# Ordering of the expert-row gathers on the GpSimd queue in the MoE expert loop

A Trainium2 kernel in raw Bass, reviewed for correctness before it was run.

## The reference

~~~python
import math
import jax, jax.numpy as jnp
from jax import lax
import numpy as np
D_MODEL = 1024
BATCH = 1
SEQ = 128
DEPTH = 2
DEC_BATCH = 1
DEC_SEQ = 256
PAST_LEN = 128
GRID_W = 64
N_EVEN = (DEPTH + 1) // 2
N_ODD = DEPTH // 2
N_MOD = 6
EPS = 1e-6
SSD_HEADDIM = 64
SSD_HEADS = D_MODEL // SSD_HEADDIM
D_SSD = SSD_HEADS * SSD_HEADDIM
SSD_GROUPS = 4
SSD_STATE = 128
SSD_CHUNK = 128
CONV_W = 5
CONV_CH = D_SSD + 2 * SSD_GROUPS * SSD_STATE
D_SGU = D_MODEL
SGU_GROUPS = 4
SGU_GDIM = D_SGU // SGU_GROUPS
SGU_CHUNK = 128
IN_COLS = D_SSD + CONV_CH + 2 * SSD_HEADS + 2 * D_SGU
MLA_HEADS = 8
Q_RANK = 384
KV_RANK = 256
QK_NOPE = 128
QK_ROPE = 64
V_HEAD = 128
QK_DIM = QK_NOPE + QK_ROPE
ROPE_AXIS = QK_ROPE // 2
ROPE_THETA = 10000.0
Q_BLOCK = 128
D_FF = 2816
N_EXPERTS = 8
TOP_K = 2
MOE_BLOCK = 128
kernel_name = 'hybrid_ssd_sgu_mla_dit_step'
def rms_norm(x):
    xf = x.astype(jnp.float32)
    return (xf * lax.rsqrt(jnp.mean(xf * xf, axis=-1, keepdims=True) + EPS)).astype(x.dtype)
def modulate(x, shift, scale):
    return rms_norm(x) * (1 + scale) + shift
def decay_matrix(cs):
    t = cs.shape[-1]
    lower = jnp.tril(jnp.ones((t, t), dtype=bool))
    return jnp.exp(jnp.where(lower, cs[..., :, None] - cs[..., None, :], -jnp.inf))
def ssd_scan(x, dt, a, bm, cm, init_state):
    f32 = jnp.float32
    b, l, h, p = x.shape
    nc = l // SSD_CHUNK
    hpg = h // SSD_GROUPS
    xc = (x.astype(f32) * dt[..., None]).reshape(b, nc, SSD_CHUNK, h, p)
    ac = jnp.moveaxis((dt * a).reshape(b, nc, SSD_CHUNK, h), 3, 1)
    a_cs = jnp.cumsum(ac, axis=-1)
    bc = bm.astype(f32).reshape(b, nc, SSD_CHUNK, SSD_GROUPS, SSD_STATE)
    cc = cm.astype(f32).reshape(b, nc, SSD_CHUNK, SSD_GROUPS, SSD_STATE)
    cb = jnp.repeat(jnp.einsum('bclgn,bcsgn->bcgls', cc, bc), hpg, axis=2)
    y_diag = jnp.einsum('bchls,bhcls,bcshp->bclhp', cb, decay_matrix(a_cs), xc)
    b_h = jnp.repeat(bc, hpg, axis=3)
    c_h = jnp.repeat(cc, hpg, axis=3)
    decay_to_end = jnp.exp(a_cs[..., -1:] - a_cs)
    chunk_states = jnp.einsum('bclhn,bhcl,bclhp->bchpn', b_h, decay_to_end, xc)
    chunk_states = jnp.concatenate([init_state.astype(f32)[:, None], chunk_states], axis=1)
    chunk_cs = jnp.cumsum(jnp.pad(a_cs[..., -1], ((0, 0), (0, 0), (1, 0))), axis=-1)
    states = jnp.einsum('bhzc,bchpn->bzhpn', decay_matrix(chunk_cs), chunk_states)
    y_off = jnp.einsum('bclhn,bchpn,bhcl->bclhp', c_h, states[:, :-1], jnp.exp(a_cs))
    y = (y_diag + y_off).reshape(b, l, h, p).astype(x.dtype)
    return y, states[:, -1].astype(init_state.dtype)
def centred_dwconv(x, w, bias):
    k = w.shape[0]
    pad = k // 2
    l = x.shape[1]
    xp = jnp.pad(x, ((0, 0), (pad, pad), (0, 0)))
    return sum(xp[:, i:i + l] * w[i] for i in range(k)) + bias
def spatial_gating(u, v, sgu_norm, w_sp, b_sp):
    b, l, _ = v.shape
    nc = l // SGU_CHUNK
    vb = (rms_norm(v) * sgu_norm).reshape(b, nc, SGU_CHUNK, SGU_GROUPS, SGU_GDIM)
    sv = jnp.einsum('gts,bcsgd->bctgd', w_sp, vb) + b_sp.T[:, :, None]
    return u * sv.reshape(b, l, D_SGU)
def ssd_sgu_mixer(h, init_state, w_in, conv_w, conv_b, dt_bias, a_log, d_skip, ssd_norm,
                  sgu_norm, w_sp, b_sp, w_out):
    b, l, _ = h.shape
    i1 = D_SSD
    i2 = i1 + CONV_CH
    i3 = i2 + 2 * SSD_HEADS
    i4 = i3 + D_SGU
    z, xbc, dt_raw, u, v = jnp.split(h @ w_in, [i1, i2, i3, i4], axis=-1)
    xbc = jax.nn.silu(centred_dwconv(xbc, conv_w, conv_b))
    xs, bm, cm = jnp.split(xbc, [D_SSD, D_SSD + SSD_GROUPS * SSD_STATE], axis=-1)
    xs = xs.reshape(b, l, SSD_HEADS, SSD_HEADDIM)
    bm = bm.reshape(b, l, SSD_GROUPS, SSD_STATE)
    cm = cm.reshape(b, l, SSD_GROUPS, SSD_STATE)
    dt = jax.nn.softplus(dt_raw.astype(jnp.float32).reshape(b, l, 2, SSD_HEADS) + dt_bias.astype(jnp.float32))
    a = -jnp.exp(a_log.astype(jnp.float32))
    y_f, s_f = ssd_scan(xs, dt[:, :, 0], a[0], bm, cm, init_state[:, 0])
    y_b, s_b = ssd_scan(xs[:, ::-1], dt[:, ::-1, 1], a[1], bm[:, ::-1], cm[:, ::-1], init_state[:, 1])
    y = y_f + y_b[:, ::-1] + xs * d_skip[:, None]
    y = rms_norm(y.reshape(b, l, D_SSD) * jax.nn.silu(z)) * ssd_norm
    y_sgu = spatial_gating(u, v, sgu_norm, w_sp, b_sp)
    out = jnp.concatenate([y, y_sgu], axis=-1) @ w_out
    return out, jnp.stack([s_f, s_b], axis=1)
def rope_rotate(x, ang):
    m = ang.shape[-1]
    cos = jnp.cos(ang)[:, None, :].astype(x.dtype)
    sin = jnp.sin(ang)[:, None, :].astype(x.dtype)
    x1, x2 = x[..., :m], x[..., m:]
    return jnp.concatenate([x1 * cos - x2 * sin, x1 * sin + x2 * cos], axis=-1)
def axial_rope(x):
    l = x.shape[1]
    rows = l // GRID_W
    row = jnp.repeat(jnp.arange(rows), GRID_W).astype(jnp.float32)
    col = jnp.tile(jnp.arange(GRID_W), rows).astype(jnp.float32)
    inv = ROPE_THETA ** (-jnp.arange(0, ROPE_AXIS, 2, dtype=jnp.float32) / ROPE_AXIS)
    xr = x[..., QK_NOPE:QK_NOPE + ROPE_AXIS]
    xc = x[..., QK_NOPE + ROPE_AXIS:]
    return jnp.concatenate([x[..., :QK_NOPE], rope_rotate(xr, row[:, None] * inv),
                            rope_rotate(xc, col[:, None] * inv)], axis=-1)
def mla_queries(h, w_dq, q_a_norm, w_uq, q_norm):
    b, l, _ = h.shape
    q = (rms_norm(h @ w_dq) * q_a_norm) @ w_uq
    return rms_norm(q.reshape(b, l, MLA_HEADS, QK_DIM)) * q_norm
def mla_compress_kv(h, w_dkv, kv_a_norm):
    kv_a = h @ w_dkv
    return rms_norm(kv_a[..., :KV_RANK]) * kv_a_norm, kv_a[..., KV_RANK:]
def mla_expand_kv(c_kv, k_pe, w_ukv, k_norm):
    b, l, _ = c_kv.shape
    kv = (c_kv @ w_ukv).reshape(b, l, MLA_HEADS, QK_NOPE + V_HEAD)
    k = jnp.concatenate([kv[..., :QK_NOPE],
                         jnp.broadcast_to(k_pe[:, :, None, :], (b, l, MLA_HEADS, QK_ROPE))], axis=-1)
    return rms_norm(k) * k_norm, kv[..., QK_NOPE:]
def attention(q, k, v):
    b, lq, h, dh = q.shape
    nb = lq // Q_BLOCK
    qb = jnp.moveaxis(q.reshape(b, nb, Q_BLOCK, h, dh), 1, 0)
    scale = dh ** -0.5
    def one_block(qi):
        s = jnp.einsum('bqhd,bkhd->bhqk', qi, k, preferred_element_type=jnp.float32) * scale
        p = jax.nn.softmax(s, axis=-1).astype(v.dtype)
        return jnp.einsum('bhqk,bkhd->bqhd', p, v)
    o = lax.map(one_block, qb)
    return jnp.moveaxis(o, 0, 1).reshape(b, lq, h, v.shape[-1])
def mla_output(o, w_o):
    b, l = o.shape[:2]
    return o.reshape(b, l, MLA_HEADS * V_HEAD) @ w_o
def swiglu(h, wg, wu, wd):
    return (jax.nn.silu(h @ wg) * (h @ wu)) @ wd
def moe_swiglu(h, w_router, wg, wu, wd):
    shp = h.shape
    t = h.reshape(-1, shp[-1])
    n_tok = t.shape[0]
    logits = jnp.einsum('td,de->te', t, w_router, preferred_element_type=jnp.float32)
    top_logit, top_e = lax.top_k(logits, TOP_K)
    gates = jax.nn.softmax(top_logit, axis=-1)
    n_assign = n_tok * TOP_K
    flat_e = top_e.reshape(-1)
    order = jnp.argsort(flat_e)
    e_sorted = flat_e[order]
    tok_sorted = order // TOP_K
    gate_sorted = gates.reshape(-1)[order]
    counts = jnp.bincount(flat_e, length=N_EXPERTS)
    padded = (counts + MOE_BLOCK - 1) // MOE_BLOCK * MOE_BLOCK
    pad_end = jnp.cumsum(padded)
    pad_start = pad_end - padded
    start = jnp.cumsum(counts) - counts
    dest = pad_start[e_sorted] + (jnp.arange(n_assign) - start[e_sorted])
    n_rows = -(-n_assign // MOE_BLOCK) * MOE_BLOCK + N_EXPERTS * MOE_BLOCK
    n_blocks = n_rows // MOE_BLOCK
    buf = jnp.zeros((n_rows, shp[-1]), t.dtype).at[dest].set(t[tok_sorted])
    block_e = jnp.minimum(jnp.searchsorted(pad_end, jnp.arange(n_blocks) * MOE_BLOCK, side='right'),
                          N_EXPERTS - 1)
    def expert_block(args):
        xb, e = args
        return (jax.nn.silu(xb @ wg[e]) * (xb @ wu[e])) @ wd[e]
    out = lax.map(expert_block, (buf.reshape(n_blocks, MOE_BLOCK, shp[-1]), block_e)).reshape(n_rows, shp[-1])
    y = jnp.zeros_like(t).at[tok_sorted].add(out[dest] * gate_sorted[:, None].astype(t.dtype))
    return y.reshape(shp)
def setup_inputs(seed: int = 0) -> dict:
    key = jax.random.key(seed)
    ks = iter(jax.random.split(key, 48))
    f32 = jnp.float32
    def nrm(shape, scale):
        return jax.random.normal(next(ks), shape, f32) * scale
    def gain(shape):
        return 1.0 + nrm(shape, 0.02)
    dt0 = jnp.exp(jax.random.uniform(next(ks), (N_EVEN, 2, SSD_HEADS), f32,
                                     minval=math.log(1e-3), maxval=math.log(1e-1)))
    dt_bias = dt0 + jnp.log(-jnp.expm1(-dt0))
    a_log = jnp.log(jax.random.uniform(next(ks), (N_EVEN, 2, SSD_HEADS), f32, minval=1.0, maxval=16.0))
    return {
        'x_prompt': nrm((BATCH, SEQ, D_MODEL), 1.0),
        'x_sample': nrm((DEC_BATCH, DEC_SEQ, D_MODEL), 1.0),
        'c': nrm((DEC_BATCH, D_MODEL), 1.0),
        'state_ssm': nrm((DEC_BATCH, N_EVEN, 2, SSD_HEADS, SSD_HEADDIM, SSD_STATE), 0.5),
        'cache_ckv': nrm((DEC_BATCH, N_ODD, PAST_LEN, KV_RANK), 1.0),
        'cache_kpe': nrm((DEC_BATCH, N_ODD, PAST_LEN, QK_ROPE), 1.0),
        'c_ctx': nrm((D_MODEL,), 1.0),
        'w_mod': nrm((DEPTH, D_MODEL, N_MOD * D_MODEL), 0.5 * D_MODEL ** -0.5),
        'b_mod': nrm((DEPTH, N_MOD * D_MODEL), 0.02),
        'w_in': nrm((N_EVEN, D_MODEL, IN_COLS), D_MODEL ** -0.5),
        'conv_w': nrm((N_EVEN, CONV_W, CONV_CH), CONV_W ** -0.5),
        'conv_b': nrm((N_EVEN, CONV_CH), 0.02),
        'dt_bias': dt_bias,
        'a_log': a_log,
        'd_skip': gain((N_EVEN, SSD_HEADS)),
        'ssd_norm': gain((N_EVEN, D_SSD)),
        'sgu_norm': gain((N_EVEN, D_SGU)),
        'w_sp': nrm((N_EVEN, SGU_GROUPS, SGU_CHUNK, SGU_CHUNK), SGU_CHUNK ** -0.5),
        'b_sp': gain((N_EVEN, SGU_GROUPS, SGU_CHUNK)),
        'w_out': nrm((N_EVEN, D_SSD + D_SGU, D_MODEL), (D_SSD + D_SGU) ** -0.5),
        'ffn_w_gate': nrm((N_EVEN, D_MODEL, D_FF), D_MODEL ** -0.5),
        'ffn_w_up': nrm((N_EVEN, D_MODEL, D_FF), D_MODEL ** -0.5),
        'ffn_w_down': nrm((N_EVEN, D_FF, D_MODEL), D_FF ** -0.5),
        'w_dq': nrm((N_ODD, D_MODEL, Q_RANK), D_MODEL ** -0.5),
        'q_a_norm': gain((N_ODD, Q_RANK)),
        'w_uq': nrm((N_ODD, Q_RANK, MLA_HEADS * QK_DIM), Q_RANK ** -0.5),
        'w_dkv': nrm((N_ODD, D_MODEL, KV_RANK + QK_ROPE), D_MODEL ** -0.5),
        'kv_a_norm': gain((N_ODD, KV_RANK)),
        'w_ukv': nrm((N_ODD, KV_RANK, MLA_HEADS * (QK_NOPE + V_HEAD)), KV_RANK ** -0.5),
        'q_norm': gain((N_ODD, QK_DIM)),
        'k_norm': gain((N_ODD, QK_DIM)),
        'w_o': nrm((N_ODD, MLA_HEADS * V_HEAD, D_MODEL), (MLA_HEADS * V_HEAD) ** -0.5),
        'router': nrm((N_ODD, D_MODEL, N_EXPERTS), D_MODEL ** -0.5),
        'moe_w_gate': nrm((N_ODD, N_EXPERTS, D_MODEL, D_FF), D_MODEL ** -0.5),
        'moe_w_up': nrm((N_ODD, N_EXPERTS, D_MODEL, D_FF), D_MODEL ** -0.5),
        'moe_w_down': nrm((N_ODD, N_EXPERTS, D_FF, D_MODEL), D_FF ** -0.5),
    }
def reference(x_prompt, x_sample, c, state_ssm, cache_ckv, cache_kpe, c_ctx, w_mod, b_mod,
              w_in, conv_w, conv_b, dt_bias, a_log, d_skip, ssd_norm, sgu_norm, w_sp, b_sp, w_out,
              ffn_w_gate, ffn_w_up, ffn_w_down,
              w_dq, q_a_norm, w_uq, w_dkv, kv_a_norm, w_ukv, q_norm, k_norm, w_o,
              router, moe_w_gate, moe_w_up, moe_w_down):
    xp, xs = x_prompt, x_sample
    silu_ctx = jax.nn.silu(c_ctx)
    silu_c = jax.nn.silu(c)
    new_ssm, new_ckv, new_kpe = [], [], []
    for i in range(DEPTH):
        j = i // 2
        mp = jnp.split(silu_ctx @ w_mod[i] + b_mod[i], N_MOD, axis=-1)
        ms = jnp.split((silu_c @ w_mod[i] + b_mod[i])[:, None, :], N_MOD, axis=-1)
        hp = modulate(xp, mp[0], mp[1])
        hs = modulate(xs, ms[0], ms[1])
        if i % 2 == 0:
            mix = (w_in[j], conv_w[j], conv_b[j], dt_bias[j], a_log[j], d_skip[j], ssd_norm[j],
                   sgu_norm[j], w_sp[j], b_sp[j], w_out[j])
            zero_state = jnp.zeros((xp.shape[0], 2, SSD_HEADS, SSD_HEADDIM, SSD_STATE), xp.dtype)
            op, ctx_state = ssd_sgu_mixer(hp, zero_state, *mix)
            os_, _ = ssd_sgu_mixer(hs, state_ssm[:, j], *mix)
            new_ssm.append(ctx_state)
        else:
            qp = mla_queries(hp, w_dq[j], q_a_norm[j], w_uq[j], q_norm[j])
            ckv_p, kpe_p = mla_compress_kv(hp, w_dkv[j], kv_a_norm[j])
            kp, vp = mla_expand_kv(ckv_p, kpe_p, w_ukv[j], k_norm[j])
            op = mla_output(attention(qp, kp, vp), w_o[j])
            new_ckv.append(ckv_p)
            new_kpe.append(kpe_p)
            qs = axial_rope(mla_queries(hs, w_dq[j], q_a_norm[j], w_uq[j], q_norm[j]))
            ckv_s, kpe_s = mla_compress_kv(hs, w_dkv[j], kv_a_norm[j])
            ks_, vs_ = mla_expand_kv(ckv_s, kpe_s, w_ukv[j], k_norm[j])
            kc, vc = mla_expand_kv(cache_ckv[:, j], cache_kpe[:, j], w_ukv[j], k_norm[j])
            os_ = mla_output(attention(qs, jnp.concatenate([kc, axial_rope(ks_)], axis=1),
                                       jnp.concatenate([vc, vs_], axis=1)), w_o[j])
        xp = xp + mp[2] * op
        xs = xs + ms[2] * os_
        hp = modulate(xp, mp[3], mp[4])
        hs = modulate(xs, ms[3], ms[4])
        if i % 2 == 0:
            fp = swiglu(hp, ffn_w_gate[j], ffn_w_up[j], ffn_w_down[j])
            fs = swiglu(hs, ffn_w_gate[j], ffn_w_up[j], ffn_w_down[j])
        else:
            fp = moe_swiglu(hp, router[j], moe_w_gate[j], moe_w_up[j], moe_w_down[j])
            fs = moe_swiglu(hs, router[j], moe_w_gate[j], moe_w_up[j], moe_w_down[j])
        xp = xp + mp[5] * fp
        xs = xs + ms[5] * fs
    new_state_ssm = jnp.stack(new_ssm, axis=1)
    new_cache_ckv = jnp.stack(new_ckv, axis=1)
    new_cache_kpe = jnp.stack(new_kpe, axis=1)
    return (xp, xs, new_state_ssm, new_cache_ckv, new_cache_kpe)
_drawn_inputs = setup_inputs
def setup_inputs(seed=0):
    import zlib
    import numpy as np
    out = dict(_drawn_inputs(seed))
    spreads = {}
    factors = {'cache_ckv': 2.901,
     'cache_kpe': 6.518,
     'd_skip': 8.0,
     'ssd_norm': 8.0,
     'sgu_norm': 8.0,
     'b_sp': 8.0,
     'q_a_norm': 8.0,
     'kv_a_norm': 2.783,
     'q_norm': 8.0,
     'k_norm': 8.0}
    for name, (base, spread) in spreads.items():
        noise = np.random.default_rng([zlib.crc32(name.encode()), seed]).standard_normal(out[name].shape)
        drawn = base * np.exp(spread * noise) if base else spread * noise
        out[name] = __import__('jax').numpy.asarray(drawn.astype(out[name].dtype))
    for name, factor in factors.items():
        out[name] = (out[name] * factor).astype(out[name].dtype)
    return out
~~~

## The kernel before

This version failed with a data race:

~~~text
RaceCondition: Single-core race (core 0)
WRITE(HTXN) without proper synchronization with prior op WRITE(HTXN) that updates xrow_loaded2 to 16, but this WRITE only waited on xrow_loaded2 >= 0. Both are SDMA packets (numbered per (queue, engine) ring, over the whole run, in the order their producers registered them): prior is packets on SWDGE queue 0 (qPoolDynamic) engines 0,1,2,3,4,5,6,7,8,9,10,11,12,13,14,15 (#7 on engine 0); current is packets on SWDGE queue 0 (qPoolDynamic) engines 0,1,2,3,4,5,6,7,8,9,10,11,12,13,14,15 (#10 on engine 0): same ring (engine 0), but no packet from #7 up to (not including) #10 carries DMB or WB, and a  [cut]
Prior Instruction I-40578 :  PL DMACopy out=[dt.float32@HTXN_set+5120:[[6144, 128], [1, 1024]]] in=[dt.float32@expert_rows_set:[[1024, 768], [1, 1024]], dt.int32@idx_set+22:[[80, 128], [1, 1]], R[Pool_val_767_40576]] queue=qPoolDynamic mode=Copy oob_is_err=False cce_op=AluOpType.bypass single_packet=False ant_dge_precooked=False  update:S[xrow_loaded2]+=16
Current Instruction I-40593 :  PL DMACopy out=[dt.float32@HTXN_set+5120:[[6144, 128], [1, 1024]]] in=[dt.float32@expert_rows_set:[[1024, 768], [1, 1024]], dt.int32@idx_set+23:[[80, 128], [1, 1]], R[Pool_val_767_40591]] queue=qPoolDynamic mode=Copy oob_is_err=False cce_op=AluOpType.bypass single_packet=False ant_dge_precooked=False  update:S[xrow_loaded2]+=16
Prior Instruction Traceback:
  File 
~~~

Parts that the change does not touch are left out, as marked.

~~~python
from contextlib import ExitStack
import numpy as np
import concourse.bass as bass
from concourse import mybir
F32 = mybir.dt.float32
I32 = mybir.dt.int32
U32 = mybir.dt.uint32
ACT = mybir.ActivationFunctionType
ALU = mybir.AluOpType
AXX = mybir.AxisListType.X
P = 128
D = 1024
KT = D // P
NT = 3
TOK = NT * P
LAT = 2 * P
EPS = 1e-6
NMOD = 6 * KT
HEADS, HD, GROUPS, STATE = 16, 64, 4, 128
HPG = HEADS // GROUPS
CCT = 16
CW = 5
PAD = CW // 2
RAW = PAD + P + PAD + LAT + PAD
CVW = RAW - 2 * PAD
TOK0 = [0, P + PAD, 2 * P + PAD]
SGRP, SGD = 4, 256
MH, QR, KVR, NOPE, ROPE, VH = 8, 384, 256, 128, 64, 128
QK = NOPE + ROPE
KTILES = 4
FF = 2816
FT = FF // P
NDN = FT // 2
NE = 8
GRID_W = 64
RING = 4
SLOT = 4096
BANKS = 8
NEG = -1e30
WIDTHS = [64, 96, 128, 160, 192, 256, 384]
PIECES = [[(0, 64)], [(0, 96)], [(0, 128)], [(0, 96), (96, 64)], [(0, 128), (128, 64)],
          [(0, 128), (128, 128)], [(0, 128), (128, 128), (256, 128)]]
NPIECE = 3
MRING = 11
MSLOT = 2048
HC = 5
ROWS = 2 * TOK
NOROW = 16384.0
YWRITES = 5
GU = [(2 * j, 2) for j in range(10)] + [(20, 1), (21, 1)]
GU_LAST = [f0 + n - 1 for f0, n in GU]
DN = [(dp, fh) for dp in range(4) for fh in range(2)]
FH = FT // 2
# ... lines 54 to 69 left out
def hybrid_trunk(nc, x_prompt, x_sample, c, state_ssm, cache_ckv, cache_kpe, c_ctx, w_mod, b_mod,
# ... lines 71 to 75 left out
    with ctx:
        def sb(name, shape, dt=F32):
            return ctx.enter_context(nc.sbuf_tensor(name, shape, dt))
        def sem(name):
            return ctx.enter_context(nc.semaphore(name))
        ring = sb("ring", [P, RING, SLOT])
        X = sb("X", [P, NT, D])
        HTXN = sb("HTXN", [P, 2 * KT * TOK])
        HT = HTXN[:, 0:KT * TOK].rearrange("p (k t) -> p k t", k=KT)
        XN = HTXN[:, KT * TOK:].rearrange("p (t d) -> p t d", t=NT)
        consts_np = constants()
        CST = sb("CST", [P, consts_np.shape[1]])
# ... lines 88 to 97 left out
        GB = sb("GB", [P, 2, D])
# ... lines 99 to 104 left out
        MOE_ARENA = 18432
        ARENA = MOE_ARENA + 3 * MSLOT
# ... lines 107 to 122 left out
        CV = cv_a.rearrange("p (c t) -> p c t", c=CCT)
        raw = raw_a.rearrange("p (b t) -> p b t", b=4)
        cb = raw_a[:, 0:NT * 512].rearrange("p (c g l) -> p c g l", c=NT, g=GROUPS)
        Z, U, V = (a.rearrange("p (t d) -> p t d", t=NT) for a in (z_a, u_a, v_a))
        XS = V
        BT = bt_a.rearrange("p (t n) -> p t n", t=NT)
        W = w_a.rearrange("p (b n) -> p b n", b=2)
# ... lines 130 to 135 left out
        YT = cv_a[:, 0:2 * KT * TOK].rearrange("p (k t) -> p k t", k=2 * KT)
# ... lines 137 to 142 left out
        VV = v4_a.rearrange("p (k n) -> p k n", k=KTILES)
# ... lines 144 to 148 left out
        KQN = kq_v[:, :, 0:D].rearrange("p b (h n) -> p b h n", h=MH)
        KQR = kq_v[:, :, D:].rearrange("p b (h n) -> p b h n", h=MH)
# ... lines 151 to 158 left out
        PR = kq_a[:, 0:4 * TOK].rearrange("p (b n) -> p b n", b=4)
        PT = xn_a[:, 768:768 + 2 * 896].rearrange("p (b n) -> p b n", b=2)
        OT = HT
# ... lines 162 to 169 left out
        PS = ps_a.rearrange("p (t s) -> p t s", t=NT)
# ... lines 171 to 209 left out
        PSUM = [ctx.enter_context(nc.psum_tensor(f"bank{b}", [P, 512], F32)) for b in range(BANKS)]
# ... lines 211 to 235 left out
        y_filled, = sems("y_filled")
        xrow_loaded = [sem(f"xrow_loaded{i}") for i in range(NPIECE)]
        MOD_WITH = {"v": 8, "u": 10}
        def kmaj(w):
# ... lines 240 to 277 left out
        WO_PARTS = 2 + (-(len(chunks) + 2)) % RING
        WO_W = -(-D // (16 * WO_PARTS)) * 16
        WO_COLS = [(n, min(WO_W, D - n)) for n in range(0, D, WO_W)][:WO_PARTS]
# ... lines 281 to 283 left out
        STATIC = len(chunks)
# ... lines 285 to 293 left out
        HIDDEN = [(s, j) for j in range(HC) for s in ("g", "T", "u") if not (s == "T" and j == 0)]
        MOE_FILLS = ([("g", 0, 0), ("u", 0, 0)] + [("X", i, q) for i in (1, 2) for q in range(2)]
# ... lines 296 to 298 left out
        MOE_PLACE, MOE_PER = {}, [0] * BANKS
# ... lines 300 to 315 left out
        MOE_CHUNKS = ([(s, j, hk) for j in range(HC) for s in ("g", "u") for hk in range(2)]
                      + [("g", HC, 0), ("u", HC, 0)] + [("d", q, 0) for q in range(NDN)])
        PER = len(MOE_CHUNKS)
# ... lines 319 to 324 left out
        TILES = [("k", 3), ("k", 0), ("k", 1), ("k", 2), ("q", 0), ("q", 1), ("q", 2)]
        HEAD_TILES = [(h, t) for h in range(MH) for t in range(NT)]
        AHEAD = 3
        TURNS = [(t, g) for t in range(NT) for g in range(GROUPS)]
        w_release, sq_at, added = {}, {}, {}
        ROOTS = ([("n", 0), "v", ("y", 0), ("y", 1), ("y", 2), ("n", 1), ("n", 2), "qa", "ckv"]
# ... lines 331 to 335 left out
        iota_dram = nc.inline_tensor(np.tile(np.arange(TOK, dtype=np.float32), (P, 1)), name="slot_numbers").ap()
        x_rows = nc.dram_tensor("expert_rows", [ROWS, D], F32, kind="Internal").ap()
        y_rows = nc.dram_tensor("expert_out", [ROWS, D], F32, kind="Internal").ap()
# ... lines 339 to 341 left out
        def _(pe):
# ... lines 343 to 723 left out
            def turn_rows(e, i, after):
                for q in range(2):
                    bank, full = moe_fill(("X", i, q), after)
                    if q == 0:
                        pe.wait_ge(xrow_loaded[i], 16 * (e if i == 0 else e + 1))
                    for k in range(4):
                        last = tp(bank[:, k * P:(k + 1) * P], xrow[:, i, (4 * q + k) * P:(4 * q + k + 1) * P], ident)
# ... lines 731 to 879 left out
            ORDER = [2, 1, 0, 3, 4, 5, 6]
# ... lines 881 to 1506 left out
            v.tensor_tensor(gpair[:, 0:3], top[:, :, 1], top[:, :, 0], ALU.subtract).then_inc(ex8_arg, 1)
            dve.wait_ge(ex8_ready, 1)
            then(v.tensor_scalar(gpair[:, 3:6], gpair[:, 0:3], 1.0, None, ALU.add))
            then(v.reciprocal(gpair[:, 3:6], gpair[:, 3:6]))
            then(v.tensor_tensor(gpair[:, 6:9], gpair[:, 0:3], gpair[:, 3:6], ALU.mult))
            v.tensor_tensor(sel, sel, oh1, ALU.add).then_inc(sel_ready, 1)
            for t in range(NT):
                dve.wait_ge(*filled(("h2", t, 1)))
                v.tensor_copy(H2[:, t, 512:1024], bank_of(("h2", t, 1))[:, :]).then_inc(drained(("h2", t, 1))[0], 1)
            dve.wait_ge(sel_ready, 1)
            then(v.memset(rank, -1.0))
            dve.wait_ge(*filled("rank"))
            then(v.scalar_tensor_tensor(rank[:, :, 0:8], bank_of("rank")[:, 0:24].rearrange("p (t e) -> p t e", t=NT), 1.0, sel, ALU.add, ALU.mult))
            then(v.tensor_scalar(rank[:, :, 0:8], rank[:, :, 0:8], -1.0, None, ALU.add))
            v.tensor_copy(cnt, bank_of("rank")[:, 24:32]).then_inc(drained("rank")[0], 1)
            dve.wait_ge(*drained("rank"))
            for t in range(NT):
                last = v.tensor_scalar(PS[:, t, :], iota, rank[:, t, 0:1], None, ALU.is_equal)
            last.then_inc(ps_ready, 1)
            then(v.memset(vsum, 0.0))
            for w_ in WIDTHS[:-1]:
                then(v.scalar_tensor_tensor(vsum, cnt, float(w_), vsum, ALU.is_gt, ALU.add))
            v.tensor_copy(vtab[:, :], vsum).then_inc(route_ready, 1)
            v.memset(base[:, 0:1], 0.0)
            then(v.tensor_copy(base[:, 1:8], cnt[:, 0:7]))
            v.tensor_copy(sum8[:, 0:1], base[:, 0:1])
            then(v.tensor_tensor(sum8[:, 1:8], base[:, 1:8], base[:, 0:7], ALU.add))
            v.tensor_copy(base[:, 0:2], sum8[:, 0:2])
            then(v.tensor_tensor(base[:, 2:8], sum8[:, 2:8], sum8[:, 0:6], ALU.add))
            v.tensor_copy(sum8[:, 0:4], base[:, 0:4])
            then(v.tensor_tensor(sum8[:, 4:8], base[:, 4:8], base[:, 0:4], ALU.add))
            then(v.tensor_copy(base, sum8))
            then(v.tensor_tensor(rank_at, rank[:, :, 0:8], base.unsqueeze(1).broadcast_to([P, NT, NE]), ALU.add))
            then(v.tensor_tensor(pick8, oh1, rank_at, ALU.mult))
            then(v.tensor_reduce(dest[:, 0, :], pick8, AXX, ALU.add))
            then(v.tensor_tensor(pick8, sel, rank_at, ALU.mult))
            then(v.tensor_reduce(dest[:, 1, :], pick8, AXX, ALU.add))
            then(v.tensor_tensor(dest[:, 1, :], dest[:, 1, :], dest[:, 0, :], ALU.subtract))
            v.tensor_copy(dest_i, small[:, 256:262]).then_inc(dest_ready, 1)
            then(v.tensor_scalar(start1, vsum, 3.0, -32.0, ALU.is_equal, ALU.mult))
            then(v.tensor_scalar(start1, start1, float(P), None, ALU.add))
            v.tensor_tensor(held[:, 0:8], cnt, start1, ALU.min)
            v.tensor_tensor(held[:, 8:16], cnt, start1, ALU.subtract)
            v.tensor_scalar(held[:, 16:24], cnt, -2.0 * P, None, ALU.add)
            v.tensor_copy(first_row[:, 0:8], base)
            v.tensor_tensor(first_row[:, 8:16], base, start1, ALU.add)
            then(v.tensor_scalar(first_row[:, 16:24], base, 2.0 * P, None, ALU.add))
            then(v.tensor_scalar(absent, held, row_of, NOROW, ALU.is_le, ALU.mult))
            then(v.scalar_tensor_tensor(row_f, first_row, row_of, absent, ALU.add, ALU.add))
            v.tensor_copy(row_i, row_f).then_inc(rows_ready, 1)
            dve.wait_ge(*filled(("ga0", 1)))
            v.tensor_copy(xe[:, 0, 4:8, :].rearrange("p k t -> p (k t)"), bank_of(("ga0", 1))[:, :]).then_inc(drained(("ga0", 1))[0], 1)
            v.tensor_scalar(is64[:, 0:8], vsum, 0.0, None, ALU.is_equal)
            then(v.tensor_scalar(is64[:, 8:16], vsum, 3.0, None, ALU.is_equal))
            then(v.scalar_tensor_tensor(is64[:, 8:16], vsum, 4.0, is64[:, 8:16], ALU.is_equal, ALU.add))
            then(v.scalar_tensor_tensor(yrow_f[:, 0:16], is64, NOROW, row_f[:, 0:16], ALU.mult, ALU.add))
            then(v.tensor_copy(yrow_f[:, 16:24], row_f[:, 16:24]))
            then(v.tensor_scalar(absent[:, 0:16], held[:, 0:16], row64_of, NOROW, ALU.is_le, ALU.mult))
            then(v.tensor_scalar(half_f, first_row[:, 0:16], row64_of, 2.0, ALU.add, ALU.mult))
            then(v.scalar_tensor_tensor(half_f, half_f, lane64_of, absent[:, 0:16], ALU.add, ALU.add))
            then(v.scalar_tensor_tensor(half_f, is64, -NOROW, half_f, ALU.mult, ALU.add))
            then(v.tensor_scalar(half_f, half_f, NOROW, None, ALU.add))
            then(v.tensor_tensor(early, dest[:, 0, :], dest[:, 1, :], ALU.min))
            then(v.tensor_tensor(late, dest[:, 0, :], dest[:, 1, :], ALU.max))
            then(v.tensor_tensor(sooner, dest[:, 0, :], dest[:, 1, :], ALU.is_lt))
            then(v.tensor_scalar(later, sooner, -1.0, 1.0, ALU.mult, ALU.add))
            then(v.tensor_tensor(ge, sooner, gpair[:, 3:6], ALU.mult))
            then(v.tensor_tensor(gtmp, later, gpair[:, 6:9], ALU.mult))
            then(v.tensor_tensor(ge, ge, gtmp, ALU.add))
            then(v.tensor_tensor(gl, later, gpair[:, 3:6], ALU.mult))
            then(v.tensor_tensor(gtmp, sooner, gpair[:, 6:9], ALU.mult))
            then(v.tensor_tensor(gl, gl, gtmp, ALU.add))
            then(v.tensor_copy(early_late[:, 0:3], early))
            then(v.tensor_scalar(gtmp, late, base[:, 7:8], NOROW, ALU.is_ge, ALU.mult))
            then(v.tensor_tensor(early_late[:, 3:6], late, gtmp, ALU.add))
            then(v.tensor_scalar(gtmp, late, base[:, 7:8], NOROW, ALU.is_lt, ALU.mult))
            then(v.tensor_tensor(early_late[:, 6:9], late, gtmp, ALU.add))
            v.tensor_copy(yrow_i, yrow_f)
            v.tensor_copy(half_i, half_f)
            v.tensor_copy(out_i, early_late).then_inc(yrows_ready, 1)
            def moe_copy(label, e, out, in_):
                dve.wait_ge(*moe_filled(label, e))
                v.tensor_copy(out, in_).then_inc(moe_drained(label, e)[0], 1)
            for s in range(2):
                for half in range(2):
                    dve.wait_ge(*drained(("gb", 3, s, half)))
            def product(j, i, e):
                dve.wait_ge(*moe_drained(("g", j, i), e))
                dve.wait_ge(*moe_filled(("u", j, i), e))
                a = sgm[:, j % 2, i, :]
                v.tensor_tensor(a, a, moe_bank_of(("u", j, i))[:, :], ALU.mult).then_inc(moe_drained(("u", j, i), e)[0], 1)
            def rows_turned(i, e):
                moe_copy(("X", i, 1), e, xe[:, i, 4:8, :].rearrange("p k t -> p (k t)"), moe_bank_of(("X", i, 1))[:, :])
            def add_rows(y, gates, t):
                for h in range(2):
                    g = GB[:, 0 if t == 0 else 1, 512 * h:512 * h + 512]
                    o, x = y[:, t, 512 * h:512 * h + 512], X[:, t, 512 * h:512 * h + 512]
                    then(v.scalar_tensor_tensor(o, o, gates[:, t:t + 1], g, ALU.mult, ALU.mult))
                    v.tensor_tensor(x, x, o, ALU.add).then_inc(x_updated, 1)
            for e in range(NE):
                product(0, 0, e)
                for i in (1, 2):
                    rows_turned(i, e)
                for i in (1, 2):
                    product(0, i, e)
                for j in range(1, HC):
                    for i in range(NPIECE):
                        product(j, i, e)
                    if e == NE - 1 and j < HC - 1:
                        dve.wait_ge(early_loaded, 16 * j)
                        add_rows(early_y, ge, j - 1)
                for i in range(NPIECE):
                    dve.wait_ge(sg5_ready, NPIECE * e + i + 1)
                    a = sgm[:, HC % 2, i, 0:256]
                    v.tensor_tensor(a, a, moe_bank_of(("gu5", i))[:, 256:512], ALU.mult).then_inc(moe_drained(("gu5", i), e)[0], 1)
                if e + 1 < NE:
                    rows_turned(0, e)
                if e > 0:
                    dve.wait_ge(y_written, 16 * YWRITES * e)
                for i in reversed(range(NPIECE)):
                    moe_copy(("y", i, 1), e, yt[:, i, 512:1024], moe_bank_of(("y", i, 1))[:, :])
            dve.wait_ge(x_updated, 3 * NT + 2 * NT)
            for t in range(NT):
                dve.wait_ge(late_loaded, 16 * (NT + t + 1))
                add_rows(late_y, gl, t)
        @block.gpsimd
        def _(pool):
            g_ = nc.gpsimd
            def by_head(a):
                return a.rearrange("p (h d) -> p h d", h=HEADS)
            def over(a):
                return a.unsqueeze(2).broadcast_to([P, HEADS, HD])
            def x_dt(t, d):
                o = 32 * t + 16 * d
                g_.tensor_tensor(by_head(xdt[:, t, d, :]), by_head(XS[:, t, :]), over(dtt[:, o:o + 16]), ALU.mult).then_inc(xdt_ready, 1)
            def x_dt_decay(n, t, d):
                pool.wait_ge(xdt_ready, n)
                o = 32 * t + 16 * d
                g_.tensor_tensor(by_head(W[:, d, :]), by_head(xdt[:, t, d, :]), over(den[:, o:o + 16]), ALU.mult).then_inc(xde_ready, 1)
            pool.wait_ge(dt_ready, 1)
            pool.wait_ge(*filled(("nt", 0, NT - 1, 1)))
            for t in range(NT):
                pool.wait_ge(*drained(("xs", t, 0)))
                pool.wait_ge(*drained(("xs", t, 1)))
            for t, d in ((1, 1), (2, 0), (2, 1)):
                x_dt(t, d)
            pool.wait_ge(ex_ready, 2)
            pool.wait_ge(*filled(("st", 1, 1)))
            pool.wait_ge(*filled((("z", 1, "p"), NT - 1)))
            x_dt(0, 0)
            x_dt_decay(4, 0, 0)
            x_dt(0, 1)
            x_dt_decay(5, 0, 1)
            x_dt(1, 0)
            pool.wait_ge(*filled(("cst", 0, 1)))
            x_dt_decay(6, 1, 0)
            pool.wait_ge(*filled(("cst", 1, 1)))
            x_dt_decay(6, 2, 1)
            for t in range(NT):
                pool.wait_ge(*drained(("cb", t)))
            for i, (t, g) in enumerate(TURNS):
                pool.wait_ge(exp_ready, i + 1)
                w8 = W[:, i % 2, :].rearrange("p (h l) -> p h l", h=8)
                g_.tensor_tensor(w8, w8, cb[:, t, g, :].unsqueeze(1).broadcast_to([P, 8, P]), ALU.mult).then_inc(wm_ready, 1)
            def at_row(n):
                return bass.IndirectOffsetOnAxis(ap=idx[:, n:n + 1], axis=0)
            def gather_rows(e, i):
                g_.indirect_dma_start(xrow[:, i, :], None, x_rows, at_row(6 + 8 * i + e),
                                      bounds_check=ROWS - 1, oob_is_err=False).then_inc(xrow_loaded[i], 16)
            def gather_out(to, t, n, loaded):
                g_.indirect_dma_start(to[:, t, :], None, y_rows, at_row(70 + 3 * n + t),
                                      bounds_check=ROWS - 1, oob_is_err=False).then_inc(loaded, 16)
            def write_out(e, i):
                pool.wait_ge(*moe_drained(("y", i, 0), e))
                pool.wait_ge(*moe_drained(("y", i, 1), e))
                g_.indirect_dma_start(y_rows, at_row(30 + 8 * i + e), yt[:, i, :], None,
                                      bounds_check=ROWS - 1, oob_is_err=False).then_inc(y_written, 16)
                if i < 2:
                    g_.indirect_dma_start(y_halves, at_row(54 + 8 * i + e), yt[:, i, 0:512], None,
                                          bounds_check=2 * ROWS - 1, oob_is_err=False).then_inc(y_written, 16)
            pool.wait_ge(dest_ready, 1)
            for t in range(NT):
                pool.wait_ge(*drained(("h2", t, 0)))
                pool.wait_ge(*drained(("h2", t, 1)))
                for k in range(2):
                    g_.indirect_dma_start(x_rows, at_row(3 * k + t), H2[:, t, :], None,
                                          bounds_check=ROWS - 1, oob_is_err=False).then_inc(xe_written, 16)
            pool.wait_ge(xe_written, 16 * 2 * NT)
            pool.wait_ge(rows_ready, 1)
            for q in range(2):
                pool.wait_ge(*filled(("ga0", q)))
            for i in (1, 2):
                gather_rows(0, i)
            gather_rows(1, 0)
            pool.wait_ge(yrows_ready, 1)
            pool.wait_ge(y_filled, 64)
            for e in range(NE):
                for i in (1, 2):
                    pool.wait_ge(*moe_filled(("X", i, 0), e))
                    pool.wait_ge(*moe_filled(("X", i, 1), e))
                    if e + 1 < NE:
                        gather_rows(e + 1, i)
                if e == NE - 1:
                    pool.wait_ge(y_written, 16 * YWRITES * e)
                    for t in range(NT):
                        gather_out(early_y, t, 0, early_loaded)
                    for t in range(NT):
                        gather_out(late_y, t, 1, late_loaded)
                if e + 1 < NE:
                    for q in range(2):
                        pool.wait_ge(*moe_filled(("X", 0, q), e))
                    if e + 2 < NE:
                        gather_rows(e + 2, 0)
                for i in range(NPIECE):
                    write_out(e, i)
            pool.wait_ge(y_written, 16 * YWRITES * NE)
            for t in range(NT):
                gather_out(late_y, t, 2, late_loaded)
        @block.sync
        def _(sp):
            def load(n):
                label, parts = chunks[n]
                s = n % RING
                if n >= RING:
                    sp.wait_ge(*released[chunks[n - RING][0]])
                for at, src in parts:
                    k, w = src.shape[1], src.shape[2]
                    sp.dma_start(ring[:, s, at:at + k * w].rearrange("p (k n) -> p k n", k=k), src).then_inc(ring_full[s], 16)
            sp.dma_start(CST[:, :], const_dram).then_inc(const_loaded, 16)
            sp.dma_start(praw[0:8, 0, :], c_ctx.rearrange("(k p) -> k p", p=P)).then_inc(prow_loaded, 16)
            sp.dma_start(praw[8:16, 0, :], c[0].rearrange("(k p) -> k p", p=P)).then_inc(prow_loaded, 16)
            sp.dma_start(praw[16:112, 0, :], b_mod.rearrange("l (m p) -> (l m) p", p=P)).then_inc(prow_loaded, 16)
            sp.dma_start(praw[0:80, 1, :], conv_w[0].rearrange("i (c p) -> (i c) p", p=P)).then_inc(prow_loaded, 16)
            sp.dma_start(praw[80:96, 1, :], conv_b[0].rearrange("(c p) -> c p", p=P)).then_inc(prow_loaded, 16)
            sp.dma_start(praw[96:104, 1, :], ssd_norm[0].rearrange("(c p) -> c p", p=P)).then_inc(prow_loaded, 16)
            sp.dma_start(praw[104:108, 1, :], b_sp[0]).then_inc(prow_loaded, 16)
            sp.dma_start(praw[108:111, 1, :], q_a_norm[0].rearrange("(c p) -> c p", p=P)).then_inc(prow_loaded, 16)
            load(0)
            sp.dma_start(X[:, 0, :], x_prompt[0]).then_inc(x_loaded, 16)
            sp.dma_start(X[:, 1:3, :], x_sample[0].rearrange("(t p) d -> p t d", p=P)).then_inc(x_loaded, 16)
            for n in range(1, RING):
                load(n)
            sp.dma_start(praw[:, 2:6, :], w_sp[0].rearrange("g t s -> t g s")).then_inc(wsp_loaded, 16)
            first_v = [l for l, _ in chunks].index(("v", 0))
            for n in range(RING, first_v):
                load(n)
            sp.wait_ge(*filled("wsp"))
            sp.dma_start(st_raw, state_ssm[0, 0].rearrange("d (i hh) q n -> (hh q) d i n", hh=2)).then_inc(st_loaded, 16)
            for k in range(2):
                sp.dma_start(y_rows[TOK * k:TOK * k + P], x_prompt[0]).then_inc(y_filled, 16)
                sp.dma_start(y_rows[TOK * k + P:TOK * k + TOK], x_sample[0]).then_inc(y_filled, 16)
            first_wout = [l for l, _ in chunks].index(("wout", 2))
            for n in range(first_v, first_wout):
                load(n)
            for d in range(2):
                sp.wait_ge(*drained(("cst", d, 0)))
                sp.wait_ge(*drained(("cst", d, 1)))
                sp.dma_start(new_state[0, 0, d].rearrange("(i hh) q n -> (hh q) i n", hh=2), cst[:, d, :, :]).then_inc(state_out, 16)
            first_dq = [l for l, _ in chunks].index("dq")
            for n in range(first_wout, first_dq):
                load(n)
            sp.wait_ge(x_updated, 2 * NT)
            sp.dma_start(ckv[:, 3, :], cache_ckv[0, 0]).then_inc(cache_loaded, 16)
            sp.dma_start(kpe[:, 3, :], cache_kpe[0, 0]).then_inc(cache_loaded, 16)
            for n in range(first_dq, first_dq + 3):
                load(n)
            sp.wait_ge(ckv_ready, 3)
            sp.dma_start(new_ckv[0, 0], ckv[:, 0, :]).then_inc(kv_out, 16)
            sp.dma_start(new_kpe[0, 0], kpe[:, 0, :]).then_inc(kv_out, 16)
            for n in range(first_dq + 3, STATIC):
                load(n)
            def moe_load(n):
                e, (kind, j, hk) = n // PER, MOE_CHUNKS[n % PER]
                if kind == "d":
                    src = kmaj(moe_w_down[0, e])[:, 2 * j:2 * j + 2, :]
                else:
                    wt = kmaj((moe_w_gate if kind == "g" else moe_w_up)[0, e])
                    src = wt[:, 4 * hk:4 * hk + 4, 512 * j:512 * j + 512] if j < HC else wt[:, :, 512 * j:]
                k = src.shape[1]
                sp.dma_start(mslot[n % MRING].rearrange("p (k n) -> p k n", k=k), src).then_inc(mslot_full[n % MRING], 16)
            for n in range(RING * SLOT // MSLOT):
                if n % 2 == 0:
                    sp.wait_ge(*released[chunks[STATIC - RING + n // 2][0]])
                moe_load(n)
            sp.wait_ge(kq_ready, len(TILES))
            sp.wait_ge(kv_out, 32)
            for n in range(RING * SLOT // MSLOT, MRING):
                moe_load(n)
            sp.wait_ge(x_updated, 3 * NT)
            sp.dma_start(iota, iota_dram).then_inc(iota_loaded, 16)
            for n in range(MRING, NE * PER):
                sp.wait_ge(moe_used, n - MRING + 1)
                moe_load(n)
            for t in range(NT):
                dst = y_prompt[0] if t == 0 else y_sample[0, (t - 1) * P:t * P, :]
                for h in range(2):
                    sp.wait_ge(x_updated, 3 * NT + 2 * NT + 2 * t + h + 1)
                    sp.dma_start(dst[:, 512 * h:512 * h + 512], X[:, t, 512 * h:512 * h + 512]).then_inc(y_out, 16)
            sp.wait_ge(state_out, 32)
            sp.wait_ge(kv_out, 32)
            sp.wait_ge(y_out, 96)
_INS = ['x_prompt', 'x_sample', 'c', 'state_ssm', 'cache_ckv', 'cache_kpe', 'c_ctx', 'w_mod', 'b_mod',
        'w_in', 'conv_w', 'conv_b', 'dt_bias', 'a_log', 'd_skip', 'ssd_norm', 'sgu_norm', 'w_sp', 'b_sp', 'w_out',
        'ffn_w_gate', 'ffn_w_up', 'ffn_w_down', 'w_dq', 'q_a_norm', 'w_uq', 'w_dkv', 'kv_a_norm', 'w_ukv',
        'q_norm', 'k_norm', 'w_o', 'router', 'moe_w_gate', 'moe_w_up', 'moe_w_down']
_OUTS = [((1, 128, 1024), 'float32'), ((1, 256, 1024), 'float32'), ((1, 1, 2, 16, 64, 128), 'float32'),
         ((1, 1, 128, 256), 'float32'), ((1, 1, 128, 64), 'float32')]
def kernel(**inputs):
    import numpy as _np
    import concourse.bacc as _bacc
    from concourse import mybir as _mybir
    from concourse.bass_utils import run_bass_kernel_spmd as _run
    nc = _bacc.Bacc("TRN2", target_bir_lowering=False, num_devices=1, dynamic_dma_scratch_size=1024)
    arrays, args = {}, []
    for name in _INS:
        a = _np.ascontiguousarray(inputs[name])
        arrays[f"in_{name}_dram"] = a
        args.append(nc.dram_tensor(f"in_{name}_dram", a.shape, _mybir.dt.from_np(a.dtype), kind="ExternalInput").ap())
    for i, (shape, dtype) in enumerate(_OUTS):
        dt = _mybir.dt.from_np(_np.dtype(dtype))
        args.append(nc.dram_tensor(f"out_{i}_dram", shape, dt, kind="ExternalOutput").ap())
    hybrid_trunk(nc, *args)
    r = _run(nc, [arrays], core_ids=[0])
    return tuple(r.results[0][f"out_{i}_dram"] for i in range(len(_OUTS)))
~~~

## The change

The GpSimd loop gathers each expert's token rows from `expert_rows` into the three pieces of `xrow`, one expert ahead of the TensorE transposes. The race detector reported that a refill of piece 2 was not ordered after the previous gather into the same piece. The change makes the GpSimd queue wait for the earlier gather's own completion semaphore, for pieces 1 and 2, before it issues the next gather. The rest of the MoE pipeline keeps its order.

~~~diff
--- before.py
+++ after.py
@@ -1703,8 +1703,9 @@
             for e in range(NE):
                 for i in (1, 2):
                     pool.wait_ge(*moe_filled(("X", i, 0), e))
                     pool.wait_ge(*moe_filled(("X", i, 1), e))
+                    pool.wait_ge(xrow_loaded[i], 16 * (e + 1))
                     if e + 1 < NE:
                         gather_rows(e + 1, i)
                 if e == NE - 1:
                     pool.wait_ge(y_written, 16 * YWRITES * e)
~~~

## The check

The check is the build for the chip, then a run in the instruction-level simulator with its race detector on. The run must end, and the outputs must be finite and agree with the reference within bounds. The ways it can end:

A. it passes
B. a data race: two accesses to the same memory (SBUF, PSUM or DRAM) that nothing orders, a PSUM bank conflict among them
C. a semaphore race: a wait that different increments can meet, or an increment or clear that is not ordered with a wait and can change what the wait sees
D. deadlock or hang: instructions wait on each other for ever, whether the build finds the cycle, the simulator stops, or the run times out
E. NaN or inf turns up in an output or on the way
F. wrong values: finite, but they differ from the reference by more than the check allows
G. a read of memory that was never written or still holds another tile's data, or an access out of bounds
H. the build refuses the kernel: no space, an operand or instruction that the hardware rules do not allow, or a check of the builder such as low-precision accumulation
I. the chip stops the program with an error

## The review, before the run

**The reported race.** The offsets `idx+22` and `idx+23` are `6 + 8*2 + e` for e = 0 and 1, so the pair is `gather_rows(0, 2)` and `gather_rows(1, 2)`. The old guard was `moe_filled(("X", 2, q), 0)`. It implies the first gather's completion only if TensorE executed `pe.wait_ge(xrow_loaded[i], ...)` in `turn_rows`.

`PIECES` gives one, two or three pieces per width. The likely reading is that an absent piece still has its fill counted but skips the load wait. That fits piece 1 (#6 against #9) not being reported. The TensorE branch is not shown, so this is an inference.

**Counts of the new wait.** For pieces 1 and 2, one gather is issued before the loop and one in each trip with `e + 1 < NE`. At the top of trip e exactly e+1 gathers have been issued, so the semaphore's final value there is `16 * (e + 1)`. At e = 7 that is 8 gathers and 128. Each piece has its own semaphore with one gather in flight, so no other increment can satisfy the wait.

**Deadlock.** The awaited DMA is already issued and needs nothing further from GpSimd. The wait adds no cycle.

**Last trip.** The wait stands outside `if e + 1 < NE`, so it also runs at e = 7. It therefore covers the last gathers should `early_y` or `late_y` overlay `xrow`.

**Piece 0, which has no added wait.** Every entry of `PIECES` holds a piece 0, so its transposes should always run. `gather_rows(1, 0)` brings `xrow_loaded[0]` to 16, and `16 * e` for expert 1 is 16. The refill `gather_rows(e + 2, 0)` follows both `moe_filled(("X", 0, q), e)` waits, so completion reaches GpSimd through TensorE. `gather_rows(7, 0)` is issued at e = 5 and its transposes are awaited at e = 6.

**WAR on `xrow`.** GpSimd waits for both X fills before refilling, so present pieces have been read. Absent pieces have no reader.

**`y_written`.** `write_out` issues 2 + 2 + 1 = 5 DMAs per expert, which equals `YWRITES`. DVE waits `16 * YWRITES * e` before it overwrites `yt`, and the next writes wait for DVE's drains. Successive experts' increments therefore do not mix.

**DRAM rows.** The early gathers and the first late gathers read rows below `base[7]`; `NOROW` puts other late rows out of bounds. `write_out(7, i)` writes rows from `base[7]` on. The y_rows and y_halves writes are split by `is64`, so they name different rows. The six unsynchronised scatters to `x_rows` were not reported, so static DRAM overlap alone does not seem to be a fault.

**Tail counts.** `x_updated` goes from 9 to 15 with the early additions and to 21 with the late ones, matching the waits of DVE and SP. `late_loaded` ends at 96, and the last wait is `16 * (3 + 3)`. The index columns end at 78, inside 80.

**Least trusted place.** `gather_out(late_y, t, 1, late_loaded)` and later `gather_out(late_y, t, 2, late_loaded)` write the same SBUF tile on the same ring, with no wait on `late_loaded` between them. By access pattern this resembles the reported pair.

The difference is `pool.wait_ge(y_written, 16 * YWRITES * NE)` = 640. The last expert's write-outs, which it covers, were queued after the first late gathers. The Trainium skill's page "DMA: Bandwidth & Descriptors" says a semaphore increment lands only after every earlier write of that engine, and that SWDGE posts from all 16 engines. The 640 therefore proves the earlier gathers landed. A detector that does not model this would report a second race.

**Shared counters.** `dve.wait_ge(early_loaded, 16 * j)` takes partial counts while three gathers share one semaphore. The same page warns against this, because one engine's later increment can fill the count. The `late_loaded` waits of 64 and 80 share the weakness.

**Numerics and initialisation.** The change touches no data. Out-of-bounds gather rows keep earlier XN contents, and their results go to out-of-bounds indices.

The reported hole is closed with exact counts. What remains is later code that the failed run never reached.

Chances: A 0.58, B 0.22, C 0.05, D 0.03, E 0.01, F 0.06, G 0.03, H 0.01, I 0.01.

Forecast: A

## The result

The version failed with a semaphore race.

~~~text
SemaphoreRace: DVE (I-40406) waits for semaphore $192 early_loaded >= 16, which can be met by Pool (I-40856) (incremented it to 16) and also by Pool (I-40862) (incremented it to 48): on hardware the wait may pass after either.
~~~

## The repair

A later version passed the same check. Against the failing version:

~~~diff
--- before.py
+++ after.py
@@ -226,19 +226,20 @@
         dt_arg, dt_exp, dt_w, dt_ln, dt_ready, dta_ready = sems("dt_arg", "dt_exp", "dt_w", "dt_ln", "dt_ready", "dta_ready")
         cs_ready, end_ready, ex_ready = sems("cs_ready", "end_ready", "ex_ready")
         xdt_ready, xde_ready, st_upd = sems("xdt_ready", "xde_ready", "st_upd")
         arg_ready, exp_ready, wm_ready, y_ready, yn_ready = sems("arg_ready", "exp_ready", "wm_ready", "y_ready", "yn_ready")
         qa_ready, ckv_ready, kq_ready, kpe_ready = sems("qa_ready", "ckv_ready", "kq_ready", "kpe_ready")
         mx_ready, pr_ready = sems("mx_ready", "pr_ready")
         ex8_arg, ex8_ready, sel_ready, route_ready = sems("ex8_arg", "ex8_ready", "sel_ready", "route_ready")
         ps_ready, sg5_ready, moe_used = sems("ps_ready", "sg5_ready", "moe_used")
         dest_ready, rows_ready, yrows_ready = sems("dest_ready", "rows_ready", "yrows_ready")
-        xe_written, y_written, early_loaded, late_loaded = sems("xe_written", "y_written", "early_loaded", "late_loaded")
+        xe_written, y_written = sems("xe_written", "y_written")
+        early_loaded, late_loaded = sems("early0", "early1", "early2"), sems("late0", "late1", "late2")
         y_filled, = sems("y_filled")
         xrow_loaded = [sem(f"xrow_loaded{i}") for i in range(NPIECE)]
         MOD_WITH = {"v": 8, "u": 10}
         def kmaj(w):
             return w.rearrange("(k p) n -> p k n", p=P)
         chunks, where, released = [], {}, {}
         full_at = [0] * RING
         def chunk(label, *parts):
             s = len(chunks) % RING
@@ -1607,33 +1608,33 @@
                 product(0, 0, e)
                 for i in (1, 2):
                     rows_turned(i, e)
                 for i in (1, 2):
                     product(0, i, e)
                 for j in range(1, HC):
                     for i in range(NPIECE):
                         product(j, i, e)
                     if e == NE - 1 and j < HC - 1:
-                        dve.wait_ge(early_loaded, 16 * j)
+                        dve.wait_ge(early_loaded[j - 1], 16)
                         add_rows(early_y, ge, j - 1)
                 for i in range(NPIECE):
                     dve.wait_ge(sg5_ready, NPIECE * e + i + 1)
                     a = sgm[:, HC % 2, i, 0:256]
                     v.tensor_tensor(a, a, moe_bank_of(("gu5", i))[:, 256:512], ALU.mult).then_inc(moe_drained(("gu5", i), e)[0], 1)
                 if e + 1 < NE:
                     rows_turned(0, e)
                 if e > 0:
                     dve.wait_ge(y_written, 16 * YWRITES * e)
                 for i in reversed(range(NPIECE)):
                     moe_copy(("y", i, 1), e, yt[:, i, 512:1024], moe_bank_of(("y", i, 1))[:, :])
             dve.wait_ge(x_updated, 3 * NT + 2 * NT)
             for t in range(NT):
-                dve.wait_ge(late_loaded, 16 * (NT + t + 1))
+                dve.wait_ge(late_loaded[t], 32)
                 add_rows(late_y, gl, t)
         @block.gpsimd
         def _(pool):
             g_ = nc.gpsimd
             def by_head(a):
                 return a.rearrange("p (h d) -> p h d", h=HEADS)
             def over(a):
                 return a.unsqueeze(2).broadcast_to([P, HEADS, HD])
             def x_dt(t, d):
@@ -1704,31 +1705,31 @@
                 for i in (1, 2):
                     pool.wait_ge(*moe_filled(("X", i, 0), e))
                     pool.wait_ge(*moe_filled(("X", i, 1), e))
                     pool.wait_ge(xrow_loaded[i], 16 * (e + 1))
                     if e + 1 < NE:
                         gather_rows(e + 1, i)
                 if e == NE - 1:
                     pool.wait_ge(y_written, 16 * YWRITES * e)
                     for t in range(NT):
-                        gather_out(early_y, t, 0, early_loaded)
+                        gather_out(early_y, t, 0, early_loaded[t])
                     for t in range(NT):
-                        gather_out(late_y, t, 1, late_loaded)
+                        gather_out(late_y, t, 1, late_loaded[t])
                 if e + 1 < NE:
                     for q in range(2):
                         pool.wait_ge(*moe_filled(("X", 0, q), e))
                     if e + 2 < NE:
                         gather_rows(e + 2, 0)
                 for i in range(NPIECE):
                     write_out(e, i)
             pool.wait_ge(y_written, 16 * YWRITES * NE)
             for t in range(NT):
-                gather_out(late_y, t, 2, late_loaded)
+                gather_out(late_y, t, 2, late_loaded[t])
         @block.sync
         def _(sp):
             def load(n):
                 label, parts = chunks[n]
                 s = n % RING
                 if n >= RING:
                     sp.wait_ge(*released[chunks[n - RING][0]])
                 for at, src in parts:
                     k, w = src.shape[1], src.shape[2]
~~~

## Why

The fault is in the tail of the MoE loop, away from the added wait, in lines both versions share. In the last trip (e = 7) the GpSimd queue issues three gathers that all count on one semaphore:

`for t in range(NT):`
`    gather_out(early_y, t, 0, early_loaded)`

Nothing waits between them, so all three can be in flight together. Each adds 16, which makes 48 in all. In the same trip DVE consumes the tiles one at a time:

`dve.wait_ge(early_loaded, 16 * j)`
`add_rows(early_y, ge, j - 1)`

For j = 1, 2, 3 the thresholds are 16, 32 and 48. Only j = 1 waits for 16, so the message concerns the wait that guards `add_rows(early_y, ge, 0)`. The only increments are the three gathers', so "incremented it to 48" names the increment that completed the total.

The code takes 16 to mean that tile 0 has arrived. The Trainium skill's page "DMA: Bandwidth & Descriptors" says a GpSimd DMA's 16 comes as +1 from each of 16 engines, which finish independently. It also says an intermediate value does not tell which bytes have landed.

Suppose five engines have finished all three gathers and a sixth has finished the first. The count is 5 × 3 + 1 = 16, while ten engines may still owe their share of tile 0. By the same sum, 32 is reached with ten engines finished and an eleventh at two, leaving five short for tile 1. Only 48 is safe, because it is the full total.

`late_loaded` has the same shape. Six gathers count on it, and DVE waits for 64, 80 and 96 with the last three in flight together. If the first three have already landed, 64 and 80 are partial counts and 96 is the full total. The tool reported only `early_loaded`, so the charge against `late_loaded` rests on the counts.

The repair gives each tile its own semaphore. `dve.wait_ge(early_loaded[j - 1], 16)` can be met only by the single gather into that tile. `dve.wait_ge(late_loaded[t], 32)` needs the full total of the two gathers into tile t, so the other tiles cannot fill the count. The new declaration and the three changed `gather_out` calls feed those semaphores. Together these lines cure the fault and do more than quiet the check: every threshold on these semaphores is now the sum of all increments its semaphore ever gets.

The change under review, `pool.wait_ge(xrow_loaded[i], 16 * (e + 1))`, neither causes nor cures this. It stays in the passing version. The earlier version already had the shared counters, but its reported failure was the `HTXN` data race; this run reports a fault in the last trip instead.

The evidence leaves two things open. No run has the semaphore split without the new wait. The fill code for absent pieces is left out, so why piece 2 raced at first remains an inference.

## On a chip

It can do harm on a chip: DVE could pass the wait for 16 or 32 while some partitions of that `early_y` tile are still old, and add wrong rows into `X`. This rests on the Trainium skill's page "DMA: Bandwidth & Descriptors", which reports stale reads on trn2 when two DMAs in flight share one semaphore. This kernel on a chip is not run, and the harm depends on DVE reaching the wait while the gathers are still landing.

## The review in hindsight

The review named the cause but chose another letter. Under "Shared counters" it wrote that `dve.wait_ge(early_loaded, 16 * j)` "takes partial counts while three gathers share one semaphore" and that "one engine's later increment can fill the count". That matches the tool's message, and the definition of C, "a wait that different increments can meet". Yet C got 0.05 and A got 0.58.

The step that went wrong was to leave this as a weakness without the sum. Three gathers with no wait between them give 48, against thresholds 16, 32 and 48; two of the three are partial. The code settles that before any run.

For `late_loaded`, "Tail counts" checked only that the final total matches the last wait. That shows the waits can be met, and says nothing about which increments meet them.

The least trust went to the two gathers into `late_y`. The repaired version keeps their order, with no wait on the late semaphores between them, and it passed.

The review was right that the reported hole was closed and that the remaining risk lay in "later code that the failed run never reached".

## What to carry to other kernels

For each wait on a DMA semaphore, add up every increment that can have been issued by that point, landed or in flight. If the threshold is below that sum, check whether different DMAs can meet the wait; where they can, give each tile that is consumed separately its own semaphore. Where a semaphore stays shared although different DMAs can meet a partial count, check that the wait is for the full total. When a change clears one reported race, review the code that the earlier run had not reported on as if it were new.
